# A change to a kernel

A Trainium2 kernel in Tile. Each change is traced through the code before it is run; then its result is given, and at the end why.

## The inputs

From the reference program:

~~~python
D_MODEL = 1024
BATCH = 1
SEQ = 1024
DEPTH = 1
CHUNK = 64
N_META = 16
Q_BLOCK = 128
N_PAD = Q_BLOCK - N_META
PREFIX = N_PAD + N_META
MIX_WIDTH = D_MODEL
RET_HEADS = 4
RET_DV = (MIX_WIDTH // 2) // RET_HEADS
RET_DK = RET_DV // 2
FOX_HEADS = 8
FOX_DH = (MIX_WIDTH // 2) // FOX_HEADS
D_FF = 2816
CONV_W = 3
ROPE_BASE = 10000.0
EPS = 1e-6
NEG = -1e30
RET_QK = RET_HEADS * RET_DK
RET_V = RET_HEADS * RET_DV
FOX_W = FOX_HEADS * FOX_DH
SPLIT_POINTS = (RET_QK, 2 * RET_QK, 2 * RET_QK + RET_V, 2 * RET_QK + 2 * RET_V,
                2 * RET_QK + 2 * RET_V + FOX_W, 2 * RET_QK + 2 * RET_V + 2 * FOX_W,
                2 * RET_QK + 2 * RET_V + 3 * FOX_W)
IN_WIDTH = 2 * RET_QK + 2 * RET_V + 3 * FOX_W + FOX_HEADS
kernel_name = "hymba_retention_fox_convffn_block"
_drawn_inputs = setup_inputs
def setup_inputs(seed: int = 0) -> dict:
    key = jax.random.key(seed)
    ks = jax.random.split(key, 13)
    f32 = jnp.float32
    return {
        "x": jax.random.normal(ks[0], (BATCH, SEQ, D_MODEL), f32),
        "meta_tokens": jax.random.normal(ks[1], (N_META, D_MODEL), f32),
        "attn_norm_g": 1.0 + 0.02 * jax.random.normal(ks[2], (DEPTH, D_MODEL), f32),
        "w_in": jax.random.normal(ks[3], (DEPTH, D_MODEL, IN_WIDTH), f32) * D_MODEL ** -0.5,
        "fox_forget_b": jax.random.uniform(ks[4], (DEPTH, FOX_HEADS), f32, 1.0, 5.0),
        "ret_norm_g": 1.0 + 0.02 * jax.random.normal(ks[5], (DEPTH, RET_V), f32),
        "w_out": jax.random.normal(ks[6], (DEPTH, MIX_WIDTH, D_MODEL), f32) * MIX_WIDTH ** -0.5,
        "ffn_norm_g": 1.0 + 0.02 * jax.random.normal(ks[7], (DEPTH, D_MODEL), f32),
        "w_up": jax.random.normal(ks[8], (DEPTH, D_MODEL, 2 * D_FF), f32) * D_MODEL ** -0.5,
        "conv_w": jax.random.normal(ks[9], (DEPTH, CONV_W, D_FF), f32) * CONV_W ** -0.5,
        "conv_b": 0.02 * jax.random.normal(ks[10], (DEPTH, D_FF), f32),
        "w_down": jax.random.normal(ks[11], (DEPTH, D_FF, D_MODEL), f32) * D_FF ** -0.5,
        "final_norm_g": 1.0 + 0.02 * jax.random.normal(ks[12], (D_MODEL,), f32),
    }
def setup_inputs(seed=0):
    import zlib
    import numpy as np
    out = dict(_drawn_inputs(seed))
    spreads = {}
    factors = {'attn_norm_g': 2.919,
     'ret_norm_g': 6.514,
     'ffn_norm_g': 4.136,
     'conv_b': 6.086,
     'final_norm_g': 2.891}
    for name, (base, spread) in spreads.items():
        noise = np.random.default_rng([zlib.crc32(name.encode()), seed]).standard_normal(out[name].shape)
        drawn = base * np.exp(spread * noise) if base else spread * noise
        out[name] = __import__('jax').numpy.asarray(drawn.astype(out[name].dtype))
    for name, factor in factors.items():
        out[name] = (out[name] * factor).astype(out[name].dtype)
    return out
~~~

## The kernel

This version passes the check below. Parts that the changes do not touch are left out, as marked.

~~~python
from contextlib import ExitStack, nullcontext
import numpy as np
import concourse.bass as bass
import concourse.tile as tile
from concourse import mybir
from concourse.bass import bass_isa
from concourse._compat import with_exitstack
F32 = mybir.dt.float32
F32R = mybir.dt.float32r
AF = mybir.ActivationFunctionType
ALU = mybir.AluOpType
PSUM = bass.MemoryType.PSUM
DRAM = bass.MemoryType.DRAM
P = 128
NM = 16
NF = 1024
NT = NM + NF
Q0 = 14
NQ = NT - Q0
KT = 8
NH_R = 4
NH_F = 8
# ... lines 23 to 29 left out
KTILES = [(P * j, min(P, NT - P * j)) for j in range(9)]
# ... lines 31 to 44 left out
XG = [0, NM + 256, NM+512, NM+768, NT]
# ... lines 46 to 72 left out
def tile_hymba_block(ctx, tc, xt, xn, wrv0, wrv1, wft, wout, wup, wdn, small, cst, rope, dtab, out):
# ... lines 74 to 77 left out
    def mk(es, name, bufs=1, **kw):
# ... lines 79 to 94 left out
    epsc = cp.tile([P, 1], F32, name="epsc")
# ... lines 96 to 100 left out
    def split(hi, lo, src, eng_lo):
        act.copy(hi, src)
        eng_lo.tensor_tensor(lo, src, f(hi), op=ALU.subtract)
    def rstd(d, n, src, scale, pl):
        pc, fc = (104, 10) if n == NT else (114, 9)
# ... lines 106 to 109 left out
        act.activation(r[:pc, :fc], ps[:pc, :fc], AF.Sqrt, bias=epsc[:pc], scale=scale)
        dve.reciprocal(r[:pc, :fc], r[:pc, :fc])
        sp.dma_start(d.rearrange("o (p c) -> (o p) c", c=fc), r[:pc, :fc])
    sp_ = mk(ctx, "st", 2)
# ... lines 114 to 121 left out
        ci = max(i for i in range(4) if XG[i] <= a)
        return xc[ci][e][:, k, a - XG[ci]:a - XG[ci] + n]
    wb = ExitStack()
    wf = mk(wb, "wf", 2)
    rb = wf.tile([P, NT], F32, name="rb", bufs=1)
    wge = ExitStack()
    wg = mk(wge, "wg", 2)
    def stage(nm, dt=F32):
        return sp_.tile([P, NT], dt, tag="st", name=nm)
    def load_ft(name, eng_lo, after=None):
# ... lines 132 to 134 left out
            raw = wf.tile([P, 512], F32, tag="raw", name="f_raw", bufs=RB)
# ... lines 136 to 162 left out
        raw = pool_.tile([P, 520], F32, tag="raw", name="rv_raw", bufs=RV)
# ... lines 164 to 168 left out
    def forget_gates(bb, z):
# ... lines 170 to 174 left out
        dve.tensor_scalar(t2, t1, 1.0, None, op0=ALU.add)
        dve.tensor_scalar(t3, t2, -1.0, None, op0=ALU.add)
        dve.tensor_scalar(t4, t3, 0.0, None, op0=ALU.is_equal)
        act.activation(t2, t2, AF.Ln)
        dve.tensor_tensor(t2, t2, t4, op=ALU.add)
        dve.tensor_tensor(t3, t3, t4, op=ALU.add)
# ... lines 181 to 194 left out
        for j in range(1, 8):
            c = slice(NH_F * j, NH_F * (j + 1))
            dve.tensor_tensor(cp_[:, c], cp_[:, c], cp_[:, NH_F * (j - 1):NH_F * j], op=ALU.add)
# ... lines 198 to 209 left out
    def head_sum(h, rs_, sq, c_):
        pool.partition_all_reduce(rs_, sq, P, bass_isa.ReduceOp.add)
        sp.dma_start(ro_d[h][:, c_], rs_[0:1, :])
    def head_rstd(h):
# ... lines 214 to 216 left out
        act.activation(r[:114, :9], r[:114, :9], AF.Sqrt, bias=epsc[:114], scale=1.0 / P)
        dve.reciprocal(r[:114, :9], r[:114, :9])
        sp.dma_start(ro2, r[:114, :9])
    def retention(p, wt, ps_first):
# ... lines 221 to 233 left out
        for b in range(4):
# ... lines 235 to 241 left out
            for j in js:
# ... lines 243 to 253 left out
                if p == 0:
                    dve.scalar_tensor_tensor(z[:r, j, :], ps[:r, 256:264], rj[:r, j:j + 1], sm[:r, S_FB:S_FB + 8],
                                             op0=ALU.mult, op1=ALU.add)
# ... lines 257 to 263 left out
                dve.tensor_tensor(t1[:r], t1[:r], t2[:r], op=ALU.add)
# ... lines 265 to 309 left out
            for s in range(2):
# ... lines 311 to 346 left out
                if b < 3:
# ... lines 348 to 356 left out
                    if b == 0:
                        dve.tensor_tensor(R[hs_], pu[hs_, 0:P], tmp[hs_], op=ALU.add)
                    else:
                        g256 = float((1.0 - 2.0 ** (-5 - h)) ** 256)
                        dve.scalar_tensor_tensor(R[hs_], R[hs_], g256, pu[hs_, 0:P], op0=ALU.mult, op1=ALU.add)
                        dve.tensor_tensor(R[hs_], R[hs_], tmp[hs_], op=ALU.add)
                    dve.tensor_tensor(R[hs_], R[hs_], pu[hs_, P:256], op=ALU.add)
# ... lines 364 to 394 left out
    pool.memset(epsc, EPS)
    warm = cp.tile([P, 1], F32, name="warm")
    act.activation(warm, ones, AF.Sqrt)
# ... lines 398 to 413 left out
    def load_x(k, gi):
# ... lines 415 to 417 left out
        lx.append(sp.dma_start(xs, xt[:, k * NT + c0:k * NT + c1]))
# ... lines 419 to 423 left out
    def rt_cols(gi):
        tiles = TT[XT[gi]:XT[gi + 1]]
# ... lines 426 to 431 left out
        act.activation(r_, r_, AF.Sqrt, bias=epsc, scale=1.0 / 1024)
# ... lines 433 to 453 left out
    def norms():
        for i, r in enumerate(rts):
            dve.tensor_copy(r9[:, XT[i]:XT[i + 1]], r[:, XT[i]:XT[i + 1]])
        rb_d = dr.tile([1, NT], F32, name="rb_d")
# ... lines 458 to 462 left out
        sp.dma_start(rb, rb_d.to_broadcast([P, NT]))
# ... lines 464 to 478 left out
        raw, rc = buf("sraw")[:, :NQ], buf("src")[:, :NQ]
        sp.dma_start(raw, mix_d[k])
        sp.dma_start(rc, ro_d[k].to_broadcast([P, NQ]))
        pool.tensor_tensor(raw, raw, rc, op=ALU.mult)
# ... lines 483 to 493 left out
                raw = wf.tile([P, 512], F32, tag="raw", name="f_raw", bufs=RB)
# ... lines 495 to 515 left out
    fq = mk(fqs, "fq", 1, side="right")
# ... lines 517 to 519 left out
    k1, kB, q1, qB, qm = [[fp.tile([P, NT], F32R, name=f"{n}{s}") for s in range(2)]
# ... lines 521 to 530 left out
    for i in range(2):
        pool.memset(f(vaH[i])[:, :, 1, :], 1.0)
        pool.memset(f(vaL[i])[:, :, 1, :], 0.0)
    mxs = [fp.tile([P, 9, 3], F32, name=f"mx{i}") for i in range(2)]
    for t in mxs:
        pool.memset(t, NEG)
    rs_d = [dr.tile([1, NQ], F32, name=f"rs{i}") for i in range(2)]
    md = [dr.tile([2, 9 * P], F32, name=f"md{i}") for i in range(2)]
    def w_split(u):
        if u < len(units_w):
            wts[u] = []
            for raw, n in raws.pop(u):
                h = wg.tile([P, 4, P], F32R, tag="fh", name="f_hi")
                l = wg.tile([P, 4, P], F32R, tag="fl", name="f_lo")
                split(h[:, :n], l[:, :n], raw.rearrange("p (a b) -> p a b", b=P)[:, :n], dve)
                wts[u].append((h, l))
    def v_tiles(vst, p, g0, g1):
        T = bank(pT)
        for j in range(g0, g1):
            r = KTILES[j][1]
            pe.transpose(T[:r, (j - g0) * P:(j - g0 + 1) * P], vst[:, P * j:P * j + r], idf)
        for a, b, r in ((g0, min(g1, 8), P), (8, g1, NT - 8 * P)):
            if a < b:
                src = T[:r, (a - g0) * P:(b - g0) * P].rearrange("p (j s e) -> p j s e", s=2, e=64)
                hi, lo = vaH[p % 2][:r, a:b, 0::2, :], vaL[p % 2][:r, a:b, 0::2, :]
                act.copy(hi, src)
                dve.tensor_tensor(lo, src, f(hi), op=ALU.subtract)
    def gate_tail(h, gt):
        o = stage("aux")[:, :NQ]
        act.activation(gt, gt, AF.Silu)
        sp.dma_start(o, ro_d[h].to_broadcast([P, NQ]))
        def step1():
            dve.tensor_tensor(gt, gt, o, op=ALU.mult)
            sp.dma_start(o, mix_d[h])
        def step2():
            dve.scalar_tensor_tensor(gt, gt, sm[:, S_RG + h:S_RG + h + 1], o, op0=ALU.mult, op1=ALU.mult)
            sp.dma_start(mixg_d[h], gt)
        return [lambda: None, step1, lambda: None, step2]
    VT = ((0, 2), (2, 4), (4, 6), (6, 9))
    mt = {}
    def dense():
        late, c = [], 0
        def add(*x):
            nonlocal c
            if not late:
                c = 0
            late.extend(x)
        def tick():
            nonlocal c
            c += 1
            if late and c >= late[0][0]:
                late.pop(0)[1]()
                c = 0
        for u, nm in enumerate(units_w):
            kind, i_ = nm[:2], int(nm[2])
            if kind == "wo":
                break
            w_dma(u + 1)
            chunks = CX_Q if kind in ("fq", "rg") else CX_T
            t0 = Q0 if kind in ("fq", "rg") else 0
            if kind in ("fq", "fk"):
                st = fq.tile([P, NT], F32, tag=kind, name=kind)
                (qst if kind == "fq" else kst)[i_] = st
            else:
                st = stage("vst" if kind == "fv" else "gate")
                st = st[:, :NQ] if kind == "rg" else st
            for ci, (a, n) in enumerate(chunks):
                ps = bank(pj)
                for k in range(KT):
                    w_h, w_l = (t[:, k % 4, :] for t in wts[u][k // 4])
                    for i, (w_, e) in enumerate(((w_h, 0), (w_h, 1), (w_l, 0))):
                        pe.matmul(ps[:, :n], lhsT=w_, rhs=X(e, k, t0 + a, n),
                                  start=(k == 0 and i == 0), stop=(k == KT - 1 and i == 2))
                        yield 120
                        tick()
                rbs = rb[:, t0 + a:t0 + a + n]
                if kind == "fq":
                    dve.scalar_tensor_tensor(st[:, t0 + a:t0 + a + n], ps[:, :n], 0.125, rbs, op0=ALU.mult, op1=ALU.mult)
                else:
                    dve.tensor_tensor(st[:, a:a + n], ps[:, :n], rbs, op=ALU.mult)
# ... lines 611 to 617 stand in the diff
                        if k < NA:
                            load_m(k, mt[k])
                    if ci in (1, 2):
                        add(*[(8, lambda k=k: split_m(k)) for k in (2 * ci - 2, 2 * ci - 1)])
            if kind == "rg":
                add(*[(14, g) for g in gate_tail(i_, st)])
        for _, g in late:
            yield 400
            g()
        wb_done[0] = True
        yield from fill(units_w.index("wo0"))
    dup = [None]
    def prep_k(h):
        p, s = divmod(h, 2)
        h_, o_ = HS[s], HS[1 - s]
        prep_c(h)
        act.copy(kB[s][h_], kst[p][h_])
        dve.tensor_tensor(k1[s][o_], kst[p][h_], f(kB[s])[h_], op=ALU.subtract)
        dup[0] = sp.dma_start(f(k1[s])[h_], f(kB[s])[h_])
    def prep_c(h):
        s = h % 2
        o = 64 - 64 * s
        cd = c_d.rearrange("i (j h p) -> i j h p", h=NH_F, p=P)
        sp.dma_start(f(kB[s])[o:o + 3, 0:NM], cd[:, 0, h, 0:NM])
        sp.dma_start(f(kB[s])[o:o + 3, NM:].rearrange("i (j p) -> i j p", p=P), cd[:, 1:9, h, :])
    def prep_q(h):
        p, s = divmod(h, 2)
        h_, o_ = HS[s], HS[1 - s]
        c = slice(Q0, NT)
        act.copy(q1[s][h_, c], qst[p][h_, c])
# ... lines 648 to 659 stand in the diff
            pe.matmul(ps[:R - q_, :n], lhsT=qm[s][:, t0 + q_:t0 + R], rhs=kB[s][:, a:a + n], start=True, stop=not last)
            if last:
                pe.matmul(ps[:R - q_, n - R:n], lhsT=msk[:, q_:R], rhs=idr[:, :R], start=False, stop=True)
            dve.tensor_reduce(mxs[s][:R - q_, j, ci:ci + 1], ps[:R - q_, :n], axis=mybir.AxisListType.X, op=ALU.max)
    def max_end(h):
        s = h % 2
        mf = fp.tile([P, 9], F32, tag="mf", name="mf", bufs=2)
        dve.tensor_reduce(mf, mxs[s], axis=mybir.AxisListType.X, op=ALU.max)
        m2 = fp.tile([P, 2, 9], F32R, tag="m2", name="m2", bufs=2)
        dve.tensor_scalar(m2[:, 0, :], mf, -1.0, None, op0=ALU.mult)
        dve.scalar_tensor_tensor(m2[:, 1, :], mf, -1.0, f(m2)[:, 0, :], op0=ALU.mult, op1=ALU.subtract)
        return m2
    def max_rows(h, m2):
        s = h % 2
        T = bank(pT)
        pe.transpose(T[:18, :P], f(m2).rearrange("p a b -> p (a b)"), idf)
        mr = fp.tile([18, P], F32, tag="mr", name="mr", bufs=1)
        act.copy(mr, T[:18, :P])
        sp.dma_start(md[s].rearrange("i (j p) -> (i j) p", p=P), mr)
        o = 64 - 64 * s + 3
        sp.dma_start(f(qB[s])[o:o + 2, Q0:P], md[s][:, 0:P - Q0])
        dup[0] = sp.dma_start(f(qB[s])[o:o + 2, P:NT], md[s][:, P:NT])
    def head_units(h):
        us = []
        for ci, (qs, qn) in enumerate(CHUNKS):
            cur, w = [], 0
            for i, (t0, r) in enumerate(KTILES):
                if t0 >= qs + qn:
                    break
                q0 = max(qs, t0)
                n = qs + qn - q0
                if w + n > 512:
                    us.append((h, ci, cur))
                    cur, w = [], 0
                cur.append((i, q0, n, w))
                w += n
            us.append((h, ci, cur))
        return us
    units = [u for h in range(NH_F) for u in head_units(h)]
    NU = len(units) // NH_F
    pt, po_ = {}, {}
    def part_s(t):
        h, ci, parts = units[t]
        s = h % 2
        ps = bank(pS)
        pf = fp.tile([P, 512], F32, tag="pf", name="pf", bufs=3)
        P2 = fp.tile([P, 2, 512], F32R, tag="P2", name="P2", bufs=4)
        spans = []
        for (i, q0, n, off) in parts:
            t0, r = KTILES[i]
            diag = q0 < t0 + r
            for e, (k_, q_) in enumerate(((k1, q1), (kB, qB))):
                pe.matmul(ps[:r, off:off + n], lhsT=k_[s][:, t0:t0 + r], rhs=q_[s][:, q0:q0 + n],
                          start=(e == 0), stop=(e == 1 and not diag))
            if diag:
                m = t0 + r - q0
                pe.matmul(ps[:r, off:off + m], lhsT=idr[:, :r], rhs=msk[:, q0 - t0:r], start=False, stop=True)
            if spans and spans[-1][0] == r:
                spans[-1][2] = off + n
            else:
                spans.append([r, off, off + n])
        for r, a, b in spans:
            act.activation(pf[:r, a:b], ps[:r, a:b], AF.Exp)
        for r, a, b in spans:
            act.copy(P2[:r, 0, a:b], pf[:r, a:b])
        pt[t] = (P2, pf, spans)
    def part_d(t):
        P2, pf, spans = pt[t]
        for r, a, b in spans:
            dve.tensor_tensor(P2[:r, 1, a:b], pf[:r, a:b], f(P2)[:r, 0, a:b], op=ALU.subtract)
    o_t = {}
    def part_v(t):
        h, ci, parts = units[t]
        p, s = divmod(h, 2)
        qs, qn = CHUNKS[ci]
        P2 = pt.pop(t)[0]
        last_u = t + 1 == len(units) or units[t + 1][:2] != (h, ci)
        if (h, ci) not in po_:
            po_[h, ci] = bank(pO)
        po = po_[h, ci]
        for x, (i, q0, n, off) in enumerate(parts):
            r = KTILES[i][1]
            vH = vaH[p % 2][:r, i, s:s + 2, :].rearrange("p a b -> p (a b)")
            vL = vaL[p % 2][:r, i, s:s + 2, :].rearrange("p a b -> p (a b)")
            fin = last_u and x == len(parts) - 1
            for e, (v_, P_) in enumerate(((vH, 0), (vH, 1), (vL, 0))):
                pe.matmul(po[:, q0 - qs:qn], lhsT=v_, rhs=P2[:r, P_, off:off + n],
                          start=(i == 0 and e == 0), stop=(fin and e == 2))
        if not last_u:
            return
        h_, o_ = HS[s], HS[1 - s]
        if h not in o_t:
            o_t[h] = fp.tile([P, NQ], F32, tag="o", name="o", bufs=2)
        o = o_t[h]
        c = slice(qs - Q0, qs - Q0 + qn)
        if h == NH_F - 1:
            dve.reciprocal(o[h_, c], po[o_, :qn])
            dve.tensor_tensor(o[h_, c], po[h_, :qn], o[h_, c], op=ALU.mult)
            act.copy(m7[0][h_, c], o[h_, c])
            dve.tensor_tensor(m7[1][h_, c], o[h_, c], f(m7[0])[h_, c], op=ALU.subtract)
            return
        act.copy(o[:, c], po[:, :qn])
        if ci == 3:
            row = 64 - 64 * s
            sp.dma_start(rs_d[s], o[row:row + 1, :])
            sr = fp.tile([P, 9], F32, tag="sr", name="sr", bufs=2)
            sp.dma_start(sr[:114], rs_d[s].rearrange("o (p c) -> (o p) c", c=9))
            o_t[h] = (o, sr)
    def norm1(h):
        s = h % 2
        o, sr = o_t[h]
        dve.reciprocal(sr[:114], sr[:114])
        sp.dma_start(rs_d[s].rearrange("o (p c) -> (o p) c", c=9), sr[:114])
        rc = stage("rc")[:, :NQ] if wA[0] is None else wA[0].tile([P, NQ], F32, tag="rc", name="rc", bufs=1)
        sp.dma_start(rc[HS[s]], rs_d[s].to_broadcast([64, NQ]))
        o_t[h] = (o, rc)
    def norm2(h):
        p, s = divmod(h, 2)
        h_ = HS[s]
        o, rc = o_t.pop(h)
        dve.tensor_tensor(o[h_], o[h_], rc[h_], op=ALU.mult)
        if p < 3:
            sp.dma_start(mixg_d[4 + p][h_, :], o[h_])
        else:
            act.copy(m7[0][h_], o[h_])
            dve.tensor_tensor(m7[1][h_], o[h_], f(m7[0])[h_], op=ALU.subtract)
    def load_m(k, m):
        raw = f(m)[:, 1, :]
        with tc.issue_after(dup[0].ins):
            sp.dma_start(raw, mixg_d[k])
    def split_m(k):
        m = mt[k]
        split(m[:, 0, :], m[:, 1, :], f(m)[:, 1, :], dve)
    hres = [dr.tile([P, NQ], F32, name=f"hres{d}") for d in range(EARLY)]
    hst = {}
    def h_load(d):
        if d < EARLY:
            hst[d] = stage("hst")[:, :NQ] if wA[0] is None or d == EARLY - 1 else wA[0].tile([P, NQ], F32, tag="hst", name="hst", bufs=2)
            sp.dma_start(hst[d], xt[:, d * NT + Q0:(d + 1) * NT])
    def fill(u0):
        pss = {}
        def part(d, ci, ks, first, stop):
            if first:
                pss[ci] = bank(pj)
            ps, (a, n) = pss[ci], CH_Q[ci]
            for k in ks:
                w_h, w_l = (t[:, k % 4, :] for t in wts[u0 + d][k // 4])
                for i, (w_, hl) in enumerate(((w_h, 0), (w_h, 1), (w_l, 0))):
                    pe.matmul(ps[:, :n], lhsT=w_, rhs=mt[k][:, hl, a:a + n],
                              start=(first and k == ks[0] and i == 0), stop=(stop and k == ks[-1] and i == 2))
                    yield 160
            if stop:
                dve.tensor_tensor(hst[d][:, a:a + n], ps[:, :n], hst[d][:, a:a + n], op=ALU.add)
        h_load(0)
        w_dma(u0 + 1)
# ... lines 815 to 824 stand in the diff
                yield from part(d, 0, range(6), True, True)
                w_split(u0 + d + 1)
                w_dma(u0 + d + 2)
                yield from part(d, 1, range(6), True, True)
            if d == 0:
                w_split(u0 + d + 1)
                w_dma(u0 + d + 2)
            yield from part(d, 2, range(6), True, True)
            sp.dma_start(hres[d], hst[d])
        w_split(u0 + EARLY + 1)
    wA, wb_done, wo_raw = [None], [False], {}
    ENG = {mybir.EngineType.PE, mybir.EngineType.DVE, mybir.EngineType.Activation, mybir.EngineType.Pool}
    LAG = 3
    so = ExitStack()
    dn = dense()
    done = [0]
    def run(upto):
        while done[0] < upto:
            c = next(dn, 0)
            if c == 0:
                done[0] = 1 << 60
            done[0] += c
    U = KT * 9 * 160
    V = U
    F = EARLY * 9 * NA * 160
    END = 11 * U + 3 * U + F + 2400
    g0 = 3 * U + U // 2
    GOAL = [g0 + (END - g0) * h // 8 for h in range(8)] + [1 << 50]
    for h, u in ((1, 5), (2, 6), (3, 9), (4, 10), (5, 13)):
# ... lines 854 to 860 stand in the diff
            head_sum(2 + s_, rs_, sqs[s_], slice(0, NQ))
        w_split(0)
        run(U + 161)
        prep_q(0)
        run(2 * U + 1)
        prep_k(0)
        for j in range(9):
            run(2 * U + V * (j + 5) // 15)
# ... lines 869 to 878 stand in the diff
            head_rstd(h)
        for t in range(len(units) + LAG):
            h, at = divmod(t, NU)
            if h < 7:
                want = GOAL[h] + (GOAL[h + 1] - GOAL[h]) * (at + 1) // NU
            else:
                want = GOAL[7] + (END - GOAL[7]) * (t - 7 * NU + 1) // (NU + LAG)
            run((done[0] + want) // 2)
            if h == 6 and at == 4:
                fqs.close()
                wA[0] = mk(fqs, "wA", side="right")
            if h == 6 and at == 4:
                m7 += [mt[7][:, 0, :], mt[7][:, 1, :]]
            if h == 6 and at == 12:
                load_m(6, mt[6])
                w6r = mk(wb, "w6r")
                for d in range(4):
                    wo_raw[d] = w6r.tile([P, (KT - NA) * P], F32, name=f"wo_raw{d}")
                    sp.dma_start(wo_raw[d], wout[d][:, NA * P:])
            if h == 7 and at == 4:
                split_m(6)
            if t < len(units):
                part_s(t)
            if 0 <= t - 1 < len(units):
                part_d(t - 1)
            if 0 < h and at == 6:
# ... lines 905 to 922 stand in the diff
                part_v(t - LAG)
        run(1 << 50)
    fqs.close()
    fa.close()
    ef.close()
    pa, pb, pc, px = (mk(ctx, n, 2, space=PSUM) for n in ("psa", "psb", "psc", "psx"))
    names.update({id(pa): "psa", id(pb): "psb", id(pc): "psc", id(px): "psx"})
    PAIR = ((0, 514, 258, 2), (514, 512, 256, 0))
    ORD = (6, 7, 0, 1, 2, 3, 4, 5)
    SEQ = (("A11", "B11"), ("S2", "T2"), ("A12", "B21"), ("S3", "T3"), ("S1", "T1"), ("A22", "T4"), ("S4", "B22"))
    CK = (KT - NA) * P
    KH = NFT // 2
    bo, ho, hw, hz = (ExitStack() for _ in range(4))
    b0 = mk(bo, "b0", side="right")
    h1 = mk(ho, "h1", side="right")
    wo = mk(hw, "wo", side="right")
    h0 = mk(hz, "h0", side="right")
    Hp = [(h0, h1)[p].tile([P, KT, PAIR[p][1]], F32, name=f"Hp{p}") for p in range(2)]
    hsave = [dr.tile([P, NQ], F32, name=f"hs{d}") for d in range(KT)]
    ops = [{}, {}]
    def b_tile(p, nm):
        if p == 0:
            ops[p][nm] = b0.tile([P, 2, 4, 258 if nm in ("B11", "B21") else 256], F32R, name=f"B0{nm}")
        else:
            n = 256
            t = xp.tile([P, KT * 272], F32R, tag="x0", name=f"B1{nm}", bufs=2) if nm == "B11" else \
                xp.tile([P, 2 * NQ], F32R, tag="xc", name=f"B1{nm}", bufs=6)
            ops[p][nm] = t[:, :8 * n].rearrange("p (h k n) -> p h k n", h=2, k=4)
        return ops[p][nm]
    w6 = [wo.tile([P, 2, CK], F32R, name=f"wo6{d}") for d in range(EARLY)]
    def load_w(d):
        raw = wf.tile([P, 512], F32, tag="raw", name="wo_raw", bufs=RB)
        for x in range(2):
            wo_raw[d + x] = raw[:, CK * x:CK * (x + 1)]
            sp.dma_start(wo_raw[d + x], wout[d + x][:, NA * P:])
    def split_w(d):
        split(w6[d][:, 0], w6[d][:, 1], wo_raw.pop(d), pool if d < 2 else dve)
    CH = {0: (0, 0, 258), 1: (0, 258, 256), 2: (1, 0, 512)}
    def rest_mm(c, di, d, w):
        p, a, n = CH[c]
        c0 = PAIR[p][0]
        ps = bank((pa, pb)[di % 2])
        k0 = NA if d < EARLY else 0
        for k in range(k0, KT):
            if d < EARLY:
                w_h, w_l = (w_[:, (k - NA) * P:(k - NA + 1) * P] for w_ in w)
            else:
                w_h, w_l = (w_[:, k % 4, :] for w_ in w[k // 4])
            for i, (w_, hl) in enumerate(((w_h, 0), (w_h, 1), (w_l, 0))):
                pe.matmul(ps[:, :n], lhsT=w_, rhs=mt[k][:, hl, c0 + a:c0 + a + n],
                          start=(k == k0 and i == 0), stop=(k == KT - 1 and i == 2))
            if k < KT - 1:
                yield None
        yield ps
    accs, sqs_ = [None] * 3, [None, 0]
    def rest_h(c, d, ps):
        p, a, n = CH[c]
        c0 = PAIR[p][0] + a
        hsl = Hp[p][:, d, a:a + n]
        dve.tensor_tensor(hsl, ps[:, :n], hsl, op=ALU.add)
        sp.dma_start(hsave[d][:, c0:c0 + n], hsl)
    di_of = {d: i for i, d in enumerate(ORD)}
    def rest_sq(c, d):
        p, a, n = CH[c]
        hsl = Hp[p][:, d, a:a + n]
        if c < 2 and d == ORD[0]:
            if c == 0:
                accs[0] = stage("acc")
                accs[0], accs[1] = accs[0][:, :258], accs[0][:, 258:514]
            act.activation(accs[c], hsl, AF.Square)
            return None
        if c == 1:
            sq = bank(pc)[:, :n]
        else:
            w = (258, 258, 516)[c]
            x = di_of[d] - (c == 0)
            if x == 0 or c == 2 and x % 2 == 0:
                sqs_[0] = stage("sq3")
            o = x % (1032 // w) * w
            sq = sqs_[0][:, o:o + n]
        act.activation(sq, hsl, AF.Square)
        return sq
    def rest_acc(c, sq, eng):
        if sq is not None:
            eng.tensor_tensor(accs[c], sq, accs[c], op=ALU.add)
    on = h1.tile([P, P], F32, name="on")
    def norm(c):
# ... lines 1010 to 1013 left out
        if c < 2:
            for j, s_ in enumerate(starts):
                pe.matmul(ps[:, j:j + 1], lhsT=accs[c][:, s_:s_ + P], rhs=ones, start=True, stop=True)
            act.activation(r, ps[:, :m], AF.Sqrt, bias=epsc, scale=1.0 / 1024)
        else:
# ... lines 1019 to 1022 left out
            dve.tensor_reduce(r, ps[:, :m * KT].rearrange("p (j i) -> p j i", j=m), mybir.AxisListType.X, ALU.add)
            act.activation(r, r, AF.Sqrt, bias=epsc, scale=1.0 / 1024)
# ... lines 1025 to 1071 left out
    def sums(ft, nm, eng=None):
# ... lines 1073 to 1076 left out
        x, y, o = {"S1": ("A21", "A22", ALU.add), "S2": ("S1", "A11", ALU.subtract),
# ... lines 1078 to 1114 left out
    def post(ft, i, p):
# ... lines 1116 to 1121 left out
        elif i == 1:
            if p == 0:
                ats[ft] = Wu.tile([P, NQ], F32, tag="at", name="at")
            at = ats[ft]
            dve.tensor_tensor(at[:, c0 + n:c0 + n + 256], B_("b"), s1t[p], op=ALU.add)
        elif i == 2:
            act.copy(ats[ft][:, c0:c0 + n], BK[ft, p, "a"][:, :n])
        elif i == 3:
# ... lines 1130 to 1132 left out
            dve.tensor_tensor(x, B_("b"), x if (ft, p) == (0, 1) else s1t[p], op=ALU.add)
        elif i == 4:
            x = bts[ft][:, fr + 256:fr + 512]
            dve.tensor_tensor(x, B_("c"), s1t[p] if (ft, p) == (0, 1) else x, op=ALU.add)
        elif i == 5:
            dve.tensor_tensor(bts[ft][:, fr:fr + 256], B_("b"), s1t[p], op=ALU.add)
        else:
            x = ats[ft][:, c0 + n:c0 + n + 256]
            dve.tensor_tensor(x, B_("c"), x, op=ALU.add)
    cas, us = {}, {}
    def conv1(ft, mid=None):
        at = ats[ft]
        cw = [sm[:, S_CW + 22 * i + ft:S_CW + 22 * i + ft + 1] for i in range(3)]
        ca = cas[ft] = stage("ca")[:, :NF]
        act.activation(ca, at[:, 0:NF], AF.Copy, scale=cw[0])
        dve.scalar_tensor_tensor(ca, at[:, 1:1 + NF], cw[1], ca, op0=ALU.mult, op1=ALU.add)
        if mid is not None:
            mid()
        dve.scalar_tensor_tensor(ca, at[:, 2:2 + NF], cw[2], ca, op0=ALU.mult, op1=ALU.add)
# ... lines 1152 to 1189 left out
        sdt[1] = sd_buf[:, 1024:2048].rearrange("p (a b) -> p a b", a=4)
        for i in range(2):
            for dh in range(2):
                sp.dma_start(sdt[0][:, 2 * i + dh], wdn[kt + KH * i][:, 512 * dh + 256 * hf:512 * dh + 256 * hf + 256])
    def sd_sum(ft):
        kt, hf = divmod(ft, 2)
        A11, A21, A12, A22 = (sdt[0][:, i] for i in range(4))
        S1, S2, S3, S4 = (sdt[1][:, i] for i in range(4))
        pool.tensor_tensor(S1, A21, A22, op=ALU.add)
        pool.tensor_tensor(S2, S1, A11, op=ALU.subtract)
        pool.tensor_tensor(S3, A11, A21, op=ALU.subtract)
        pool.tensor_tensor(S4, A12, S2, op=ALU.subtract)
        for nm, t in zip(("S1", "S2", "S3", "S4"), (S1, S2, S3, S4)):
            sp.dma_start(s_d[nm][kt][:, 256 * hf:256 * hf + 256], t)
    DSEQ = (("A11", "B11"), ("S2", "T2"), ("A12", "B21"), ("S3", "T3"), ("S1", "T1"), ("A22", "T4"), ("S4", "B22"))
    DORD = (1, 0, 3, 2, 5, 4, 6)
    d_raw, d_units, d_next, d_two, d_last = {}, {}, [0], [None], [None]
    dp = [None, None, None]
    def d_src(nm, kt):
        if nm[0] == "A":
            return wdn[kt + KH * (int(nm[2]) - 1)][:, 512 * (int(nm[1]) - 1):512 * int(nm[1])]
        return (s_d if nm[0] == "S" else u_d)[nm][kt]
    def d_load(g):
        if g < 7 * KH and g not in d_raw:
            i, kt = DORD[g // KH], g % KH
            if g < 2:
                d_raw[g] = Wr.tile([P, 2, 512], F32, tag="uraw", name="d_raw", bufs=2)
            elif g < 6:
                if g % 2 == 0:
                    d_two[0] = xp.tile([P, KT * 272], F32, tag="x0", name="d_raw", bufs=2) if g == 2 else \
                        xp.tile([P, 2 * NQ], F32, tag="xc", name="d_raw", bufs=6)
                d_raw[g] = d_two[0][:, 1024 * (g % 2):1024 * (g % 2 + 1)].rearrange("p (a b) -> p a b", a=2)
            else:
                d_raw[g] = dp[0].tile([P, 2, 512], F32, tag="draw", name="d_raw", bufs=6)
            for x in range(2):
                d_last[0] = sp.dma_start(d_raw[g][:, x], d_src(DSEQ[i][x], kt))
    def d_unit():
        g, x = divmod(d_next[0], 2)
        if g >= 7 * KH:
            return
        d_next[0] += 1
        if x == 0:
            d_load(g)
        lo = (d_next[0] - 13) % 12 < 8
        pl, nb = (Wu, 6) if g < 6 else (dp[1], 8) if lo else (dp[2], 4)
        t = pl.tile([P, 2, 512], F32R, tag="unit", name="d_u", bufs=nb)
        split_u(t, d_raw[g][:, x], dve)
        d_units[g, x] = t
        if x == 1:
            d_raw.pop(g)
            if dp[0] is not None:
                d_load(g + 6)
    X = Y = None
    def d_mm(g, j, c, n, new):
        i, kt = DORD[g // KH], g % KH
        a_, b_ = d_units[g, 0], d_units[g, 1]
        ps = (X, Y)[i in (1, 3, 5)][j]
        for m, (wi, hl) in enumerate(((0, 0), (0, 1), (1, 0))):
            pe.matmul(ps[:, c:c + n], lhsT=a_[:, wi, j * P:(j + 1) * P], rhs=b_[:, hl, c:c + n],
                      start=(new and m == 0), stop=(kt == KH - 1 and m == 2), skip_group_check=i in (2, 3, 5, 6))
    wz = ExitStack()
    LA = 3
    with tc.manual_schedule(engines=ENG):
        pool.memset(on, 1.0)
        load_w(4)
        for d in range(2):
            split_w(d)
        def h_loads(p):
            c0, cw, _, _ = PAIR[p]
            for d in ORD:
                sp.dma_start(Hp[p][:, d, :], hres[d][:, c0:c0 + cw] if d < EARLY else
                             xt[:, d * NT + Q0 + c0:d * NT + Q0 + c0 + cw])
        def wo_w(d):
            return (w6[d][:, 0], w6[d][:, 1]) if d < EARLY else wts[units_w.index(f"wo{d}")]
        def mm(c, di):
            *_, r = rest_mm(c, di, ORD[di], wo_w(ORD[di]))
            return r
        h_loads(0)
        nrm, sq = {}, {}
        for di, d in enumerate(ORD):
# ... lines 1270 to 1277 stand in the diff
                h_loads(1)
        r = mm(1, 0)
        rest_h(1, 6, r)
        rest_sq(1, 6)
        nrm[0] = norm(0)
        next(nrm[0])
        g = rest_mm(1, 1, 7, wo_w(7))
        for _ in range(5):
            next(g)
        prs[0] = next(nrm[0])
        *_, r = g
        hn(0, 0, 1, 2)
        rest_h(1, 7, r)
        sq = rest_sq(1, 7)
        hn(0, 3)
        for di, d in enumerate(ORD[2:], 2):
            r = mm(1, di)
            if di == 2:
                b_hi(0, "B11")
                b_lo(0, "B11", pool)
            rest_h(1, d, r)
            rest_acc(1, sq, dve)
            sq = rest_sq(1, d)
        hn(0, 4)
        rest_acc(1, sq, dve)
        hn(0, 5, 6)
        g = rest_mm(2, 0, 6, wo_w(6))
        for _ in range(3):
            next(g)
        nrm[1] = norm(1)
        next(nrm[1])
        for _ in range(3):
            next(g)
        prs[1] = next(nrm[1])
        *_, r = g
        hn(0, 7)
        b_hi(0, "B21")
        b_lo(0, "B21", pool)
        hn(1, 4, 5, 6, 7)
        b_hi(0, "B22")
        hn(1, 0, 1, 2, 3)
        b_lo(0, "B22", pool)
        rest_h(2, 6, r)
        sq2 = [rest_sq(2, 6)]
        r = mm(2, 1)
        b_sub(0, "T1")
        b_sub(0, "T2")
        b_hi(0, "T2")
        b_sub(0, "T3")
        rest_h(2, 7, r)
        sq2.append(rest_sq(2, 7))
        wb.close()
        Wr = mk(wz, "Wr")
        raw_load(0, Wr)
        nrm = norm(2)
        next(nrm)
        def units0():
            fu = xp.tile([P, 2 * NQ], F32R, tag="xc", name="fu", bufs=6)[:, :2048].rearrange("p (i h n) -> p i h n", i=2, h=2)
            first.update({(0, i): fu[:, i] for i in range(2)})
            unit(0, 0)
            unit(0, 1)
        todo = [[lambda: b_lo(0, "T2", dve)],
                [lambda: b_hi(0, "T3"), lambda: b_sub(0, "T4")],
                [lambda: b_lo(0, "T3", dve), lambda: b_hi(0, "T1"), lambda: b_hi(0, "T4")],
                [lambda: sums(0, "S1", dve), lambda: sums(0, "S2", dve), units0],
                [],
                []]
        for di, d in enumerate(ORD[2:], 2):
            r = mm(2, di)
            rest_h(2, d, r)
            sq2.append(rest_sq(2, d))
            if di > 2:
                nrm.send(sq2.pop(0))
            for t_ in todo.pop(0):
                t_()
        hz.close()
        hw.close()
        Wu = mk(wz, "Wu")
        Wx = mk(wz, "Wx")
        raw_load(1, Wx)
# ... lines 1358 to 1514 left out
        def d_post(i, j):
            ps = (X, Y)[i in (1, 3, 5)][j]
            if i == 0:
                if j % 2 == 0:
                    s1d[j] = stage("s1d")[:, :NF] if j else Wu.tile([P, NQ], F32, tag="at", name="s1d")
                    s1d[j], s1d[j + 1] = s1d[j][:, 0:512], s1d[j][:, 512:1024]
                act.copy(s1d[j], ps)
                for d, c in ((j, H1), (4 + j, H0), (4 + j, H1)):
                    pool.tensor_tensor(H[d][:, c], H[d][:, c], s1d[j], op=ALU.add)
                return
            for d, c in {1: [(j, H1)], 2: [(j, H0)], 3: [(4 + j, H1)], 4: [(4 + j, H1)], 5: [(4 + j, H0)]}[i]:
                dve.tensor_tensor(H[d][:, c], ps, H[d][:, c], op=ALU.add)
        es = None
        acs = {}
        def sq_add(ci, d):
# ... lines 1530 to 1534 left out
            else:
# ... lines 1536 to 1539 left out
                else:
                    (pool if ci == 0 and d < 4 else dve).tensor_tensor(acs[ci], acs[ci], sq, op=ALU.add)
# ... lines 1542 to 1552 left out
        def f_dg(ci):
            m = FCH[ci][1] // P
            r = es.tile([P, 4], F32, tag="fr", name="fr", bufs=3)[:, :m]
            act.activation(r, prd[ci][:, :m], AF.Sqrt, bias=epsc, scale=1.0 / 1024)
# ... lines 1557 to 1585 left out
        def f_emit(ci, d, pre=False):
# ... lines 1587 to 1642 left out
        for hf in range(2):
            for j in range(4):
# ... lines 1645 to 1647 left out
                dve.tensor_tensor(hsl, X[j][:, 256 * hf:256 * hf + 256], hsl, op=ALU.add)
# ... lines 1649 to 1672 left out
def _tables():
    f64 = np.float64
    inv = (np.float32(1.0) / (np.float32(10000.0) ** (np.arange(32, dtype=np.float32) / np.float32(32)))).astype(np.float32)
    t = np.arange(NT)
# ... lines 1677 to 1681 left out
    for p in range(2):
# ... lines 1683 to 1686 left out
        row = np.concatenate([cw.reshape(NT, 128), sw.reshape(NT, 256)], 1)
# ... lines 1688 to 1695 left out
        same = (k // 64) == (q // 64)
# ... lines 1697 to 1705 left out
def _pack(inputs):
    a = {k: np.asarray(v) for k, v in inputs.items()}
# ... lines 1708 to 1726 left out
    return {k: np.ascontiguousarray(x) for k, x in ar.items()}
def kernel(**inputs):
# ... lines 1729 to 1732 left out
    args = [nc.dram_tensor(n, v.shape, mybir.dt.from_np(v.dtype), kind="ExternalInput").ap() for n, v in arrays.items()]
# ... lines 1734 to 1739 left out
~~~

## The check

Each version is built for the chip and then run in the instruction-level simulator with its race detector on. The run must end, and the outputs must be finite and agree with the reference within bounds. A version can fail by a data race, a semaphore race, a deadlock, NaN or inf, wrong values, a read of memory that it has not written, or a refusal by the build. The simulator fills memory that was never written with NaN and refuses most reads of bytes that still belong to an earlier tile. Tile gives a tile its slot at its first write; tiles of one tag take their slots in the order in which the code first writes them, while other ready work may be reordered; a deadlock over slots is found when the kernel is built.

## Change 1, to the kernel above

~~~diff
--- before.py
+++ after.py
@@ -611,7 +611,7 @@
                 if ci == 1:
                     w_split(u + 1)
                 if kind == "fv":
-                    add((16, lambda st=st, i_=i_, g=VT[ci]: v_tiles(st, i_, *g)))
+                    add((28, lambda st=st, i_=i_, g=VT[ci]: v_tiles(st, i_, *g)))
                 if nm == "fv3":
                     for k in (2 * ci, 2 * ci + 1):
                         mt[k] = xbuf(ci, f"m{k}")[:, :2 * NQ].rearrange("p (i n) -> p i n", i=2)
@@ -648,12 +648,14 @@
         sp.dma_start(f(qm[s])[h_, c], f(q1[s])[h_, c])
         dve.tensor_tensor(qB[s][h_, c], qst[p][h_, c], f(q1[s])[h_, c], op=ALU.subtract)
         dup[0] = sp.dma_start(f(q1[s])[o_, c], f(q1[s])[h_, c])
-    def max_step(h, j):
+    def max_step(h, j, only=None):
         s = h % 2
         t0, R = KTILES[j]
         q_ = Q0 if j == 0 else 0
         w = min(NT, P * j + P)
         for ci, a in enumerate(range(0, w, 512)):
+            if only not in (None, ci):
+                continue
             n = min(512, w - a)
             last = a + n == w
             ps = bank(pS)
@@ -815,10 +817,10 @@
         for d in range(EARLY):
             h_load(d + 1)
             if d == 0:
+                split_m(4)
                 yield from part(d, 0, range(4), True, False)
+                split_m(5)
                 yield from part(d, 1, range(4), True, False)
-                split_m(4)
-                split_m(5)
                 yield from part(d, 0, range(4, 6), False, True)
                 yield from part(d, 1, range(4, 6), False, True)
             else:
@@ -854,7 +856,8 @@
         GOAL[h] = max(GOAL[h], u * U + 1)
     for h, u in ((2, 7), (4, 11)):
         GOAL[h] = min(GOAL[h], u * U)
-    SPLIT = (4, 4, 5, 5, 6, 7, 8, 8, 9)
+    MAXS = [(j, ci) for j in range(9) for ci in range((min(NT, P * j + P) + 511) // 512)]
+    SPLIT = {4: 3, 5: 3, 6: 2, 7: 2, 8: 2, 9: 3}
     with tc.manual_schedule(engines=ENG):
         for s_ in range(2):
             rs_ = fp.tile([P, NQ], F32, tag="o", name="rss", bufs=2)
@@ -869,10 +872,11 @@
             max_step(0, j)
         run(2 * U + V * 14 // 15)
         m2 = max_end(0)
+        run(2 * U + V + 1 + U // 8)
+        max_rows(0, m2)
+        run(2 * U + V + 1 + U // 4)
         prep_k(1)
         prep_q(1)
-        run(2 * U + V + 1 + U // 8)
-        max_rows(0, m2)
         scale_rows(1, lambda n: fp.tile([P, NQ], F32, tag="o", name=n, bufs=2))
         run(GOAL[0])
         for h in range(2, 4):
@@ -905,18 +909,25 @@
                 norm1(h - 1)
             if 0 < h and at == 10:
                 norm2(h - 1)
+            if t == len(units):
+                act.activation(warm, epsc, AF.Sqrt)
             if t < len(units):
                 if h < 7:
                     if at == 0 and h > 0:
                         prep_q(h + 1)
                     if at == 1 and h > 0:
                         prep_k(h + 1)
-                    for j in range(9):
-                        if SPLIT[j] == at:
-                            max_step(h + 1, j)
-                    if at == SPLIT[8]:
+                    if at in SPLIT:
+                        lo = sum(v for k, v in SPLIT.items() if k < at)
+                        n_ = SPLIT[at]
+                        b0_ = done[0]
+                        for x in range(n_):
+                            max_step(h + 1, *MAXS[lo + x])
+                            if x < n_ - 1:
+                                run(b0_ + max(0, want - b0_) * (x + 1) // n_)
+                    if at == 9:
                         m2 = max_end(h + 1)
-                    if at == SPLIT[8] + 1:
+                    if at == 10:
                         max_rows(h + 1, m2)
             run(want)
             if t - LAG >= 0:
@@ -1270,8 +1281,6 @@
             r = mm(0, di)
             if di < 4:
                 split_w(di + 2)
-                if di == 0:
-                    act.activation(warm, epsc, AF.Sqrt)
             rest_h(0, d, r)
             rest_acc(0, rest_sq(0, d), dve if di == 7 else pool)
             if di == 1:
~~~

### Trace

1. Hunks in order.
 - `add((16,` becomes `add((28,`: later `v_tiles` (bank `pT`, `vaH`/`vaL`, tag "st").
 - `max_step` gains `only`, selecting one `ci` (bank `pS`, `mxs[s][..., j, ci]`).
 - `fill`: `split_m(4)` and `split_m(5)` move among the parts for d=0.
 - `SPLIT` becomes a dict over the new `MAXS`.
 - Prologue: `max_rows(0, m2)` moves ahead of `prep_k(1)`/`prep_q(1)`, which now follow `run(2 * U + V + 1 + U // 4)` (pool "fq", tags "fq" and "fk").
 - Head loop: the `warm` activation at `t == len(units)`; (j, ci) steps with inner `run`; `max_end` at 9, `max_rows` at 10.
 - Tail: the old `warm` activation is removed.

2. `v_tiles` delay. A chunk has 8 k-tiles x 3 = 24 ticks. `X` keeps a chunk inside one of the four `XG` groups, so a unit has 4 chunks and 96 ticks. Adds come at ticks 0, 24, 48 and 72 after the first chunk end; pops come at 28, 56, 84 and 112. The last is 40 ticks (4800) after the unit, 0.42 U. Is that too late for head 2? `units_w` is not printed, but `(2, 6)` puts fv1's end by 6U. With `g0` = 3.5U and a step of about 1.7U, head 2 starts near 6.9U, after 6.42U. For fv3 the leftovers run in the 400-cost flush after 14U, while head 6's first `part_v` is near 14.3U and needs only low key tiles. Those were popped earlier.

3. `vaH[p % 2]` overwrite. fv2 writes the buffer that heads 0 and 1 read. Moving `v_tiles` later moves these writes further from those reads, so this suspicion closes.

4. `MAXS`. For j=0..3, w = 128(j+1) ≤ 512 gives 1 piece each, 4 in all. For j=4..7, w = 640..1024 gives 2 each, 8. For j=8, w = 1040 gives 3. Total 15. `SPLIT` sums to 3+3+2+2+2+3 = 15, so every piece is taken once. `max_end` at 9 comes after the pieces at 9. The condition `only not in (None, ci)` behaves for ci=0, because 0 is compared by equality. Each piece takes a fresh `bank(pS)`, and its own `tensor_reduce` reads it at once.

5. `m2` now goes to `max_rows` at 10. `norm2(h-1)` at 10 comes earlier in the body and shares no tile with it. The next head's `part_s` reads `qB` rows, which are ordered by tracked dependencies through the DMA.

6. `fill` for d=0. `part(d, 0, range(4))` reads mt[0..3]; k=4 and 5 are read only from the third part on, after both splits. In each split the ACT copy reads plane 1 before the DVE subtract writes it. This closes. The `warm` activation reads `epsc` and writes `warm`, both [P,1] SBUF, with the same form as the old call.

7. Prologue: is fq0's tile still needed when unit 3 writes its own? Tile lines: `fq = mk(fqs, "fq", 1, side="right")` and `st = fq.tile([P, NT], F32, tag=kind, name=kind)`. Each of the tags "fq" and "fk" has one slot. `prep_q(1)` has p=0 and reads `qst[0]` in `act.copy(q1[s][h_, c], qst[p][h_, c])` and in a DVE subtract. `prep_k(1)` reads `kst[0]` the same way.

8. Which unit is index 3? The list is left out, so it is bounded from printed lines. END counts `11 * U + 3 * U`, 14 units before wo. `run(U + 161)` then `prep_q(0)`, and `run(2 * U + 1)` then `prep_k(0)`, place fq0 and fk0 at 0 and 1. Head 1 performs `prep_q(2)` at 0 and `prep_k(2)` at 1, reading `qst[1]` and `kst[1]` to their last column. Its start is GOAL[1], about 5.2U, with floor `(1, 5)`. An unfinished unit 5 cannot supply either, so fq1 and fk1 both lie in indices 2..4. Index 2 cannot hold one: in the passing version its first chunk would be written near 2.25U, ahead of `prep_k(1)`/`prep_q(1)` near 2.93U, against the same one-slot tag. So indices 3 and 4 hold fq1 and fk1 in some order.

9. Exact count. U = 8·9·160 = 11520, and a unit is 96 yields of 120 = 11520, so unit 3 starts at done = 34560. Its chunk 0 ends with the 24th yield at done = 34560 + 2880 = 37440. The chunk's DVE write comes when the generator is resumed after that yield. The old calls ended at 3U + 1 + 1440 with both preps already issued near 2.93U. The new target is `2 * U + V + 1 + U // 4` = 34560 + 1 + 2880 = 37441. At 37440, `while done[0] < upto` still holds, so `next` runs once more. It ticks, executes `dve.scalar_tensor_tensor(st[:, t0 + a:...], ps..., rbs...)` (or the `tensor_tensor` for fk), and issues chunk 1's first matmul. Only then do `prep_k(1)` and `prep_q(1)` run. The `+ 1` is what carries it past the chunk boundary.

10. Does anything free the slot first? The first write of the new "fq" or "fk" tile needs release of the previous tile, and that release depends on all its accessors, including `prep_q(1)` or `prep_k(1)`. Each prep has a DVE `tensor_tensor` reading the old tile. These instructions are traced under `tc.manual_schedule(engines=ENG)`, whose set holds DVE, so DVE keeps code order. The DVE write of unit 3's chunk 0 stands ahead and waits for the slot; the DVE subtract that would free it stands behind. The Trainium skill's PSUM page gives DVE a strict FIFO, so the later subtract cannot pass. The cycle closes.

11. Do later heads repeat it? Head 2 is capped by `min(GOAL[h], 7 * U)` and does `prep_q(3)` at 0; head 4 is capped at 11U. Those caps keep the last readers ahead of fq2 and fq3. The prologue has lost that protection for head 1 by one resume.

12. Ranking. The slot cycle on "fq"/"fk" is certain on every schedule and is met while the build allocates slots, before any value exists. The other hunks show no fault. The forecast is a deadlock: unit 3's first DVE write waits for a tile whose last DVE reader is queued behind it.

Verdict before the run: it deadlocks (chance of passing: 6 in 100).

### Result

The version deadlocked.

~~~text
DeadlockException: Deadlock detected!
Tile f_raw_3601 (needed by I-3602, InstDMACopy from kernel.py::495) is waiting for a slot of tag 'raw' of pool 'wf' (bufs=2); all of that tag's slots are held by f_raw_3406, f_raw_3408.
Tile fq_3410 (needed by I-3448, InstTensorScalarPtr from kernel.py::608) is waiting for a slot of tag 'fq' (without tag= or offset=, a tile's tag is its name) of pool 'fq' (bufs=1); all of that tag's slots are held by fq_2981.
Tile psD_3516 (needed by I-3517, InstMatmult from kernel.py::602) is waiting for a slot of tag 'psD' (without tag= or offset=, a tile's tag is its name) of pool 'psD' (bufs=2); all of that tag's slots are held by psD_3411, psD_3449.
If the tiles on a line above must be live at the same time, raise bufs= for their tag or give some of them another tag.
  line 1744, in kernel: with tile.TileContext(nc, schedule_with_timeline_sim=True) as tc:
~~~

## Trying a fix

Steps 9 and 10 found it. Tile fq_3410, needed by I-3448 at kernel.py::608, waits for the one slot of tag 'fq', held by fq_2981, which `prep_q(1)` still reads. The f_raw_3601 and psD_3516 lines follow from the stalled queue. The preps must precede 37440, with margin.

~~~diff
--- before.py
+++ after.py
@@ -875,5 +875,5 @@
         run(2 * U + V + 1 + U // 8)
         max_rows(0, m2)
-        run(2 * U + V + 1 + U // 4)
+        run(2 * U + V + 1 + 3 * U // 16)
         prep_k(1)
         prep_q(1)
~~~

The target becomes 36721, so the run stops at 36840, five matmuls before chunk 0 ends; both preps then precede the write that needs the 'fq' slot, and still follow `max_rows(0, m2)`. The cap at 7U leaves head 2's preps ahead too. A hidden risk is the delay of 28: it holds the 'st' tile of a V unit past the next unit's first write, while `norm1` takes the other slot. Chance of passing: 70 in 100.

The patched version passed the check.

The run confirms that the build no longer stops on tag `fq` and that the outputs pass; nothing ran on a chip. It cures the fault and gives up a sixteenth of U of the preps' delay. "The preps must precede 37440" is too strict: at 37440 itself the write is not issued yet. The forecast's 'st' risk rests partly on the left-out `units_w` and chunk lists, and the run met no deadlock there. No run tested the other hunks alone.

## Why change 1 failed

A slot is taken at a tile's first write and released only after every accessor of the earlier tile. That is the Tile rule, and under `tc.manual_schedule(engines=ENG)` DVE also keeps code order. Before the change both preps stood after `run(2 * U + V * 14 // 15)` and `max_end(0)`, near 2.93U and inside unit 2, so the last readers of the old tile always preceded unit 3's first write.

On a chip. The build stops while the instructions are being ordered, so no program exists and nothing reaches a chip.

The trace in hindsight. The forecast was right. Steps 9 and 10 decided it, and the count of step 9 holds exactly. The strict FIFO that step 10 cites stands on the Trainium skill's PSUM page, but the deadlock at build needs only the code order that `tc.manual_schedule(engines=ENG)` keeps. The message settles what step 8 left as "some order": the blocked tile is an fq tile, so unit 3 is the fq unit.

Step 2 is false in "a step of about 1.7U". The printed `split_w(di + 2)` and `load_w(4)` imply EARLY = 6, and `range(4, 6)` implies NA = 6. So F = 4.5U, END is about 18.7U, and the step is about 1.9U. Head 2 is then capped at 7U, and head 6 starts near 14.9U, so its first `part_v`, which comes LAG iterations of the head loop later, cannot be "near 14.3U". Step 8's "about 5.2U" should be about 5.4U. None of these changes the finding.

Steps 2 and 8 rest on the left-out `units_w` and chunk lists. The patched version passed with the delay of 28 in place, which agrees with the finding that this hunk causes no deadlock.

To carry over. When a change moves the last accesses of a tile later and engines keep code order, check whether the first write of a later tile that needs its slot now stands ahead of any of those accesses in an engine's order, or ahead of something that they depend on. Where a counted `run(...)` sets that order, count the yields exactly, including the extra resume that a `+ 1` can cause.
